# A change to a kernel

A Trainium2 kernel in Tile. Each change is traced through the code before it is run; then its result is given, and at the end why.

## The inputs

From the reference program:

~~~python
D_MODEL = 1024
BATCH = 1
SEQ = 512
DEPTH = 2
HY_WIDTH = D_MODEL // 4
HY_GROUPS = 4
ATT_WIDTH = D_MODEL // 2
ATT_HEADS = 4
ATT_HEAD_DIM = ATT_WIDTH // (2 * ATT_HEADS)
POOL_WINDOWS = (2, 4, 8, 16)
POOL_WIDTH = D_MODEL - HY_WIDTH - ATT_WIDTH
POOL_GROUP = POOL_WIDTH // len(POOL_WINDOWS)
IN_WIDTH = 3 * HY_WIDTH + 3 * ATT_WIDTH + POOL_WIDTH
ROPE_THETA = 500000.0
ROPE_DIM = ATT_HEAD_DIM // 4
Q_BLOCK = 128
HY_EMB = 33
HY_BANDS = (HY_EMB - 1) // 2
HY_FILTER_HIDDEN = 64
HY_DECAY_TARGET = 1e-2
HY_FAST_DECAY = 0.3
HY_SLOW_DECAY = 1.5
HY_SHIFT = 0.0
N_GROUPS = 4
EXPERTS_PER_GROUP = 4
N_EXPERTS = N_GROUPS * EXPERTS_PER_GROUP
TOP_K_IN_GROUP = 2
D_EXPERT = 256
PLE_DIM = 256
LN_EPS = 1e-5
RMS_EPS = 1e-5
DN_ALPHA = (2 * DEPTH) ** 0.25
DN_BETA = (8 * DEPTH) ** -0.25
kernel_name = 'hybrid_hyena_diffattn_pool_hmoe_encoder'
~~~

The reference program's inputs, by name, type and shape:

~~~text
x: float32 [1, 512, 1024]
p: float32 [2, 1, 512, 256]
ln0_g: float32 [1024]
ln0_b: float32 [1024]
w_in: float32 [2, 1024, 2560]
hy_conv_w: float32 [2, 3, 768]
hy_conv_b: float32 [2, 768]
hy_fw1: float32 [2, 33, 64]
hy_fb1: float32 [2, 64]
hy_freq1: float32 [2, 64]
hy_fw2: float32 [2, 64, 64]
hy_fb2: float32 [2, 64]
hy_freq2: float32 [2, 64]
hy_fw3: float32 [2, 64, 512]
hy_bias: float32 [2, 256]
att_lq1: float32 [2, 64]
att_lk1: float32 [2, 64]
att_lq2: float32 [2, 64]
att_lk2: float32 [2, 64]
att_subln_g: float32 [2, 128]
pool_w: float32 [2, 4, 64, 64]
pool_b: float32 [2, 4, 64]
pool_scale: float32 [2, 256]
w_out: float32 [2, 1024, 1024]
ln1_g: float32 [2, 1024]
ln1_b: float32 [2, 1024]
moe_wgc: float32 [2, 1024, 4]
moe_bgc: float32 [2, 4]
moe_wgf: float32 [2, 1024, 16]
moe_bgf: float32 [2, 16]
moe_w1: float32 [2, 16, 1024, 256]
moe_w3: float32 [2, 16, 1024, 256]
moe_w2: float32 [2, 16, 256, 1024]
ple_wg: float32 [2, 1024, 1024]
ple_bg: float32 [2, 1024]
ple_wp: float32 [2, 256, 1024]
ln2_g: float32 [2, 1024]
ln2_b: float32 [2, 1024]
~~~

## The kernel

This version passes the check below. Parts that the changes do not touch are left out, as marked.

~~~python
import contextlib
import math
import numpy as np
import concourse.bass as bass
import concourse.tile as tile
from concourse import mybir
F32 = mybir.dt.float32
F32R = mybir.dt.float32r
BF16 = mybir.dt.bfloat16
I32 = mybir.dt.int32
AF = mybir.ActivationFunctionType
OP = mybir.AluOpType
AX = mybir.AxisListType
PSUM = bass.MemoryType.PSUM
DRAM = bass.MemoryType.DRAM
D = 1024
S = 512
NT = 4
DEPTH = 2
IN_W = 2560
NE = 16
ALPHA = (2 * DEPTH) ** 0.25
LN_EPS = 1e-5
RMS_EPS = 1e-5
MAGIC = 12582912.0
TWO_PI_HI = 6.28125
TWO_PI_LO = 2.0 * math.pi - 6.28125
C_ID = 0
C_TRI = 128
C_ALT = 256
C_COS = 520
C_SIN = 584
C_DESC = 648
C_PINV = 652
C_PW = 684
C_ROW = 686
C_IOTA = 690
C_N = 818
VEC = [
# ... lines 40 to 42 left out
VOFF = {}
# ... lines 44 to 47 left out
NVEC = _o
# ... lines 49 to 110 left out
SLOT = 1056
HALF = 544
def _view(t, shape):
    if len(shape) == 2:
        return t
    letters = "abcdef"[:len(shape) - 1]
    return t.rearrange(f"p ({' '.join(letters)}) -> p {' '.join(letters)}", **dict(zip(letters, shape[1:])))
def flat(t):
    n = len(t.shape) - 1
    if n == 1:
        return t
    letters = " ".join("abcdef"[:n])
    return t.rearrange(f"p {letters} -> p ({letters})")
class Trunk:
    NSLOT = 33
    NHALF = 7
    FSTEPS = (1, 1), (1, 2), (1, 4), (1, 5)
    P_A = 6, 3
    H = 1, 4, 2, 1
    WAIT = [0] * 8
    W = [[3, 3, 1.5, 1.5, 3, 1.5, 1, 1]] * 4
    N = 5, 2, 2, 1
    R = 6,
    E_END = 13
    PLE_AT = 8
    P_END = 5, 3
    P_LN = 16, 2
    P_MOE = 14, 3
    def __init__(self, ctx, tc, A, C, out, dbg=None):
        self.ctx, self.tc, self.nc = ctx, tc, tc.nc
        self.A, self.C, self.out, self.dbg = A, C, out, dbg or {}
        pool = lambda name, bufs=1, **kw: ctx.enter_context(tc.tile_pool(name=name, bufs=bufs, **kw))
# ... lines 143 to 145 left out
        self.slots = pool("slots")
        self.xp = pool("xe", 2)
        self.sm = pool("small", 2)
        self.dp = pool("dram", space=DRAM)
# ... lines 150 to 153 left out
    def s4(self, shape, name, dt=F32):
        n = int(np.prod(shape[1:]))
        return _view(self.slots.tile([128, n], dt, name=name, tag="s4", bufs=self.NSLOT,
                                     padded_shape=[128, SLOT]), shape)
    def s2(self, shape, name, dt=F32):
        n = int(np.prod(shape[1:]))
        return _view(self.slots.tile([128, n], dt, name=name, tag="s2", bufs=self.NHALF,
                                     padded_shape=[128, HALF * 4 // mybir.dt.size(dt)]), shape)
    def ps(self, name):
        return self.pp.tile([128, 512], F32, name=name, tag="bank")
    def dump(self, name, ap):
        if name in self.dbg:
            self.nc.gpsimd.dma_start(self.dbg[name], ap)
    def mm3(self, ps, a, b, start, stop):
        mm = self.nc.tensor.matmul
        mm(ps, a[0], b[0], start=start, stop=False)
        mm(ps, a[0], b[1], start=False, stop=False)
        mm(ps, a[1], b[0], start=False, stop=stop)
    def split(self, hi, lo, src):
        self.nc.scalar.copy(hi, src)
        self.nc.vector.tensor_sub(lo, src, hi.bitcast(F32))
    def add(self, srcs, shape, emit):
        self.units.append((srcs, shape, emit))
    def pump(self, upto_raw, upto_split):
# ... lines 178 to 185 left out
        while self.nsplit <= min(upto_split, self.nraw - 1):
# ... lines 187 to 191 left out
            self.nsplit += 1
    def fill(self, n=1):
        for _ in range(n):
            while self.pos < len(self.units) and not self.work(None):
                pass
        self.credit = 0.0
    def fill_us(self, us):
        self.credit += us
        while self.credit > 0 and self.pos < self.stop:
            self.work(1)
    def work(self, pieces):
        p = self.pos
        if self.cur is None:
            self.pump(p, p)
            self.cur = self.units[p][2](self.parts.pop(p))
            self.fresh = True
        done = 0
        for us in self.cur:
            done += 1
            self.credit -= us
            if self.fresh and us:
                self.fresh = False
                self.pump(p + self.ahead_raw, p + self.ahead_split)
# ... lines 215 to 219 left out
    def row_bcast(self, src, n):
        return bass.AP(tensor=src.tensor, offset=src.offset, ap=[[0, 128], [1, n]])
    def gain(self, g, b):
        out = []
        for src in (g, b):
            t = self.s4([128, 1024], "gain")
            self.nc.sync.dma_start(t, self.row_bcast(src, 1024))
            out.append(t)
        return out
    def rsqrt(self, out, x, scale, eps, n):
        nc = self.nc
        xh = self.sm.tile([128, n], F32, name="rs_x", tag=f"rsx{n}")
        nc.vector.tensor_scalar(xh, x, -0.5 * scale, -0.5 * eps, op0=OP.mult, op1=OP.add)
        half = self.sm.tile([128, n], I32, name="rs_h", tag=f"rsh{n}")
        nc.vector.tensor_scalar(half, xh.bitcast(I32), 1, None, op0=OP.logical_shift_right)
        y = self.sm.tile([128, n], I32, name="rs_y", tag=f"rsy{n}")
        nc.vector.tensor_scalar(y, half, -1.0, 1597463007.0 + 1073741824.0 - 4194304.0, op0=OP.mult, op1=OP.add)
        y = y.bitcast(F32)
        t = self.sm.tile([128, n], F32, name="rs_t", tag=f"rst{n}")
        for step in range(3):
            dst = out if step == 2 else y
            if n == 1:
                nc.vector.scalar_tensor_tensor(t, y, y, xh, op0=OP.mult, op1=OP.mult)
            else:
                nc.vector.tensor_mul(t, y, y)
                nc.vector.tensor_mul(t, t, xh)
            nc.vector.scalar_tensor_tensor(dst, t, 1.5, y, op0=OP.add, op1=OP.mult)
    def behind(self):
        return self.tc.issue_after(self.last) if self.last is not None else contextlib.nullcontext()
    def ln(self, x, y, gb, sums=None, eps=LN_EPS):
        nc = self.nc
        rs = self.sm.tile([128, 1], F32, name="lnrs")
        if sums is None:
            st = self.sm.tile([128, 2, 6], F32, name="bnst")
            nc.vector.bn_stats(st[:, 0], x[:, 0:512])
            nc.vector.bn_stats(st[:, 1], x[:, 512:1024])
            mv = self.sm.tile([128, 2], F32, name="bnmv")
            nc.vector.bn_aggr(mv, st)
            mean, var, scale = mv[:, 0:1], mv[:, 1:2], 1.0
        else:
            mean, var, scale = sums
        nc.vector.scalar_tensor_tensor(y, x, mean, gb[0], op0=OP.subtract, op1=OP.mult)
        self.rsqrt(rs, var, scale, eps, 1)
        self.last = nc.vector.scalar_tensor_tensor(y, y, rs, gb[1], op0=OP.mult, op1=OP.add).ins
    def moments(self, x, sums):
        nc = self.nc
        mean = self.sm.tile([128, 1], F32, name="lnmean", bufs=4)
        neg = self.sm.tile([128, 1], F32, name="lnneg", bufs=4)
        nc.vector.tensor_scalar(neg, sums[:, 0:1], sums[:, 1:2], -1.0 / 1024, op0=OP.add, op1=OP.mult)
        var = self.sm.tile([128, 1], F32, name="lnvar", bufs=4)
        nc.scalar.activation(self.s2([128, 1024], "lnsq", BF16), x, AF.Square, bias=neg, accum_out=var)
        nc.vector.tensor_scalar(mean, neg, -1.0, None, op0=OP.mult)
        return mean, var, 1.0 / 1024
    def transpose_hl(self, src, hi, lo):
        nc = self.nc
        for half in range(2):
            ps = self.ps("tr")
            for k in range(4):
                c = (half * 4 + k) * 128
                nc.tensor.transpose(ps[:, k * 128:(k + 1) * 128], src[:, c:c + 128], self.ident)
            ks = slice(half * 4, half * 4 + 4)
            self.split(hi[:, ks], lo[:, ks], ps.rearrange("p (k n) -> p k n", k=4))
    def stream_tile(self, h, hT, t):
        ts = slice(t * 128, (t + 1) * 128)
        self.transpose_hl(h, hT[0][:, :, ts], hT[1][:, :, ts])
    def new_hT(self):
        return [self.big.tile([128, 8, 512], F32R, name=f"hT{x}", tag="big") for x in range(2)]
    def setup(self):
# ... lines 288 to 294 left out
        self.ones = self.cp.tile([128, 128], F32, name="ones")
        nc.vector.memset(self.ones, 1.0)
        self.tri_b = self.cp.tile([128, 128], BF16, name="tri_b")
        nc.vector.tensor_copy(self.tri_b, cst[:, C_TRI:C_TRI + 128])
        self.ones_b = self.cp.tile([128, 128], BF16, name="ones_b")
        nc.vector.memset(self.ones_b, 1.0)
    def setup_late(self):
# ... lines 302 to 309 left out
        self.vec = self.cp.tile([128, NVEC], F32, name="vec")
        nc.vector.tensor_copy(self.vec, ps[:, :NVEC])
        self.pw = self.cp.tile([128, DEPTH * 2, 128], F32, name="pw")
# ... lines 313 to 319 left out
        for _ in range(2):
            x = self.xp.tile([128, 1024], F32, name="xe", tag="xe")
            nc.vector.memset(x, 0.0)
    def lam(self):
# ... lines 324 to 331 left out
        s = self.sm.tile([128, 2, 2], F32, name="lam_s")
        nc.vector.tensor_reduce(s, lq[:, :, :, 0], axis=AX.X, op=OP.add)
        nc.scalar.activation(s, s, AF.Exp)
        self.nlam = self.cp.tile([128, DEPTH], F32, name="nlam")
# ... lines 336 to 339 left out
    def lam_init(i):
        return 0.8 - 0.6 * math.exp(-0.3 * i)
    def v(self, name, row):
        o = VOFF[name] + row
        return self.vec[:, o:o + 1]
    def filter_hidden(self):
        nc, A = self.nc, self.A
        NP = 516
# ... lines 348 to 359 left out
        for step in (1, 2):
            fr, fb = self.v(f"hy_freq{step}", 0), self.v(f"hy_fb{step}", 0)
            bias = self.sm.tile([128, 1], F32, name="fbias")
            nc.vector.tensor_mul(bias, fr, fb)
            arg = self.hdn
            for h in range(2):
                ps = self.ps("fh")
                hs = slice(h * (NP // 2), (h + 1) * (NP // 2))
                nc.tensor.matmul(ps[:, :NP // 2], w[:k], x[:k, hs], start=True, stop=True)
                if step == 2 and h == 0:
                    arg = self.s2([128, NP], "farg")
                nc.scalar.activation(arg[:, hs], ps[:, :NP // 2], AF.Identity, scale=fr, bias=bias)
# ... lines 372 to 380 left out
    def load_forward(self):
        self.tabf = []
        for b in range(2):
            t = self.s4([128, 2, 512], "tabf")
            self.nc.sync.dma_start(t, self.C["tabf"][b].rearrange("(n p) f -> p n f", p=128))
            self.tabf.append(t)
    def load_inverse(self):
        self.tabi = []
        for b in range(2):
            t = self.s4([128, 4, 258], "tabi")
            self.nc.sync.dma_start(t, self.C["tabi"][b].rearrange("(n p) f -> p n f", p=128))
            self.tabi.append(t)
    def filters(self, i):
# ... lines 394 to 419 left out
        for ct in range(2):
            cs = slice(ct * 128, ct * 128 + 128)
            sq = self.sm.tile([128, 2], F32, name="ksum")
            ed = self.sm.tile([128, 2], F32, name="kend")
# ... lines 424 to 436 left out
            tot = self.sm.tile([128, 1], F32, name="ktot")
            nc.vector.tensor_add(tot, sq[:, 0:1], sq[:, 1:2])
            rs = self.sm.tile([128, 1], F32, name="krs")
# ... lines 440 to 453 left out
    def add_proj_t(self, i, col, evac):
        w = self.A["w_in"][i]
        st = {}
        def emit(q):
            def f(wp):
                if q == 0:
                    st["ps"] = [self.ps("pj") for _ in range(2)]
                for k in range(4):
                    for c in range(2):
                        self.mm3(st["ps"][c], [x[:, k, c * 128:(c + 1) * 128] for x in wp],
                                 [x[:, q * 4 + k] for x in self.hT], q == 0 and k == 0, q == 1 and k == 3)
                    if q == 1 and k == 3:
                        for c in range(2):
                            evac(c, st["ps"][c])
                    yield 1.28
            return f
# ... lines 470 to 475 left out
        def evac(c, ps):
            if c == 0:
                st["o"] = self.hx[part] = self.s4([128, 2, 512], f"hx{part}")
            ct = part * 2 + c
            w = [self.v("hy_conv_w", i * 18 + r * 6 + ct) for r in range(3)]
            o = st["o"][:, c]
            nc.scalar.activation(o, ps, AF.Identity, scale=w[1], bias=self.v("hy_conv_b", i * 6 + ct))
            nc.vector.scalar_tensor_tensor(o[:, 1:], ps[:, :511], w[0], o[:, 1:], op0=OP.mult, op1=OP.add)
            nc.vector.scalar_tensor_tensor(o[:, :511], ps[:, 1:], w[2], o[:, :511], op0=OP.mult, op1=OP.add)
        self.add_proj_t(i, part * 256, evac)
    def hyena_conv(self, i, ct):
# ... lines 487 to 517 left out
        y512 = self.sm.tile([128, 1], F32, name="y512")
# ... lines 519 to 542 left out
    def new_y(self, tile_no, src):
        y = self.s4([128, 2, 512], "YT", F32R)
        self.split(y[:, 0], y[:, 1], src)
        self.YT[tile_no] = y
    def add_pool(self, i):
        def evac(c, ps):
            PD = 16
            u = self.s2([128, 512 + 2 * PD], "pu")
            self.nc.vector.memset(u[:, :PD], 0.0)
            self.nc.vector.memset(u[:, PD + 512:], 0.0)
            self.nc.scalar.copy(u[:, PD:PD + 512], ps)
            self.pu[c] = u
        self.add_proj_t(i, 2304, evac)
    def pool_mix(self, i, c):
        nc = self.nc
        PD = 16
        W = 512 + 2 * PD
# ... lines 560 to 563 left out
        for step in range(1, 2 * c + 2):
            nlo, nhi = lo + r, hi - r
            nxt = self.s2([128, W], "pwin")
            last = step == 2 * c + 1
            p0 = 64 if last else 0
            nc.vector.tensor_add(nxt[p0:, nlo:nhi], win[p0:, nlo - r:nhi - r], win[p0:, nlo + r:nhi + r])
            if last:
# ... lines 571 to 583 left out
        bs = self.sm.tile([128, 1], F32, name="pbs")
# ... lines 585 to 590 left out
    def add_head(self, i, j, before=None):
        w = self.A["w_in"][i]
        st = {"w": []}
        def mms(ps, t, q, wp):
            for k in range(2):
                self.mm3(ps[:, :384], [x[:, q * 2 + k, t * 128:(t + 1) * 128] for x in self.hT],
                         [x[:, k] for x in wp], q == 0 and k == 0, q == 3 and k == 1)
        def emit(q):
            def f(wp):
                st["w"].append(wp)
                if before is not None:
                    if q < 3:
                        yield 0.01
                        return
                    self.new_u()
                    before(0)
                    for t in range(NT):
                        self.stream_tile(self.h[t], self.hT, t)
                        if t + 1 < NT:
                            before(t + 1)
                        ps = self.ps("pj")
                        for n, x in enumerate(st["w"]):
                            mms(ps, t, n, x)
                        self.head_evac(t, ps)
                        yield 15.36 if t == NT - 1 else 0
                    return
                if q == 0:
                    st["ps"] = [self.ps("pj") for _ in range(NT)]
                if q == 3:
                    self.new_u()
                for t in range(NT):
                    mms(st["ps"][t], t, q, wp)
                    if q == 3:
                        self.head_evac(t, st["ps"][t])
                    yield 0.96
            return f
        for q in range(4):
            srcs = [((lambda r, s=s: r[:, :, s * 128:(s + 1) * 128]),
                     w[q * 256:(q + 1) * 256, 768 + s * 512 + j * 128:768 + s * 512 + (j + 1) * 128]
                     .rearrange("(k p) n -> p k n", p=128)) for s in range(3)]
            self.add(srcs, [2, 384], emit(q))
    def new_u(self):
        self.uqk = self.s4([128, NT, 4, 64], "uqk")
        self.uv = self.s2([128, NT, 128], "uv")
    def head_evac(self, t, ps):
        self.nc.scalar.copy(flat(self.uqk[:, t]), ps[:, 0:256])
        self.nc.scalar.copy(self.uv[:, t], ps[:, 256:384])
# ... lines 638 to 673 left out
    def attention(self, i, j):
# ... lines 675 to 677 left out
        def scores(t):
            ts = slice(t * 128, (t + 1) * 128)
            mx = self.sm.tile([128, 2], F32, name="mx")
            sm = self.sm.tile([128, 2], F32, name="smx")
# ... lines 682 to 689 left out
            rs = self.sm.tile([128, 2], F32, name="rsm")
# ... lines 691 to 694 left out
        def transposes(t):
            if t % 2 == 0:
                st["aT"] = [self.s4([128, NT, 256], "aT", F32R) for _ in range(2)]
            p = st.pop(t)
            pt = self.ps("at")
            for k in range(NT):
                nc.tensor.transpose(pt[:, k * 128:(k + 1) * 128], p[:, 0, k * 128:(k + 1) * 128], self.ident)
            hs = slice((t % 2) * 128, (t % 2) * 128 + 128)
            self.split(st["aT"][0][:, :, hs], st["aT"][1][:, :, hs], pt.rearrange("p (k n) -> p k n", k=NT))
        def values(half):
            if half == 0:
                st["o"] = self.ps("ov")
            o = st["o"][:, half * 256:(half + 1) * 256]
            for k in range(NT):
                self.mm3(o, [vh[:, x, k] for x in range(2)], [x[:, k] for x in st["aT"]], k == 0, k == NT - 1)
        W = self.WAIT
# ... lines 711 to 727 left out
        g = self.sm.tile([128, 1], F32, name="sg")
# ... lines 729 to 731 left out
        if j == 3:
            y = self.s4([128, 2, 512], "YT", F32R)
            nc.scalar.activation(y[:, 0], o, AF.Copy, scale=g)
            nc.vector.scalar_tensor_tensor(y[:, 1], o, g, y[:, 0].bitcast(F32), op0=OP.mult, op1=OP.subtract)
        else:
            og = self.s2([128, 512], "og")
            nc.scalar.activation(og, o, AF.Copy, scale=g)
# ... lines 739 to 742 left out
        rs = self.sm.tile([128, NT], F32, name="ors")
# ... lines 744 to 756 left out
    def add_mix(self, i, rows, c, first):
# ... lines 758 to 762 left out
        def emit(n):
            def f(wp):
                if n == 0:
                    st["ps"] = [self.ps("mo") for _ in range(NT)]
                last = n == len(parts) - 1
                for t in range(NT):
                    for k, r in enumerate(parts[n]):
                        y = self.YT[r]
                        self.mm3(st["ps"][t], [y[:, x, t * 128:(t + 1) * 128] for x in range(2)],
                                 [x[:, k] for x in wp], n == 0 and k == 0, last and k == len(parts[n]) - 1)
                    if last:
                        nc.vector.scalar_tensor_tensor(self.h[t][:, cs], self.h[t][:, cs], ALPHA if first else 1.0,
                                                       st["ps"][t], op0=OP.mult, op1=OP.add)
                    yield 0.64 * len(parts[n])
            return f
# ... lines 778 to 780 left out
    def add_last_mix(self, i):
        def emit(wp):
            self.wlast = wp
            yield 0.01
        self.add([(lambda r: r, self.A["w_out"][i][640:768])], [1024], emit)
    def last_mix(self, t):
        y = self.YT[5][0]
        self.lm[t] = [self.ps("mo") for _ in range(2)]
        for c in range(2):
            self.mm3(self.lm[t][c], [y[:, x, t * 128:(t + 1) * 128] for x in range(2)],
                     [x[:, c * 512:(c + 1) * 512] for x in self.wlast], True, True)
    def last_sum(self, t):
        h, rs = self.h[t], self.YT[5][1]
        sums = self.sm.tile([128, 2], F32, name="lnsum", bufs=4)
        with self.behind():
            for c in range(2):
                cs = slice(c * 512, (c + 1) * 512)
                self.nc.vector.scalar_tensor_tensor(h[:, cs], self.lm[t][c], rs[:, t:t + 1], h[:, cs], op0=OP.mult,
                                                    op1=OP.add, accum_out=sums[:, c:c + 1])
            self.sums[t] = self.moments(h, sums)
    def norm1(self, i, t):
        h = self.h[t]
        self.ln(h, h, self.gb, self.sums.pop(t))
        self.nc.gpsimd.dma_start(self.hd[t * 128:(t + 1) * 128], h)
        self.nc.gpsimd.dma_start(self.yd[t * 128:(t + 1) * 128, 512:], h[:, 512:])
        self.dump(f"h1_{i}_{t}", h)
    def gate_weights(self, i):
        nc, A = self.nc, self.A
        raw = self.sm.tile([128, 8, 20], F32, name="gwr", bufs=1)
        nc.sync.dma_start(raw[:, :, 0:4], A["moe_wgc"][i].rearrange("(k p) n -> p k n", p=128))
        nc.sync.dma_start(raw[:, :, 4:20], A["moe_wgf"][i].rearrange("(k p) n -> p k n", p=128))
        gb = self.sm.tile([128, 20], F32, name="gb", bufs=1)
        for src, a, n in ((A["moe_bgc"][i], 0, 4), (A["moe_bgf"][i], 4, 16)):
            nc.sync.dma_start(gb[:, a:a + n], self.row_bcast(src, n))
        gw = self.sm.tile([128, 2, 8, 20], F32R, name="gwhl", bufs=1)
        self.split(gw[:, 0], gw[:, 1], raw)
        self.gate = gw, gb
    def logits(self, half):
        nc = self.nc
        gw, _ = self.gate
        lt = self.ps("lgT")
        hs = slice(half * 256, half * 256 + 256)
        for k in range(8):
            self.mm3(lt[:20, hs], [gw[:, x, k] for x in range(2)], [x[:, k, hs] for x in self.hT], k == 0, k == 7)
        ls = self.sm.tile([128, 256], F32, name="lgs", bufs=1)
        nc.scalar.copy(ls[:20], lt[:20, hs])
        for x in range(2):
            t = half * 2 + x
            nc.tensor.transpose(self.lps[:, t * 20:(t + 1) * 20], ls[:20, x * 128:(x + 1) * 128],
                                self.ident[:20, :20])
    def rt(self, shape, name, dt=F32):
        return self.sm.tile(shape, dt, name="rt_" + name, bufs=1)
    def route(self, i):
        nc = self.nc
        _, gb = self.gate
        rt = self.rt
        lg = rt([128, NT, 20], "lg")
        nc.vector.tensor_add(lg, self.lps[:, 0:80].rearrange("p (t n) -> p t n", t=NT),
                             gb[:, None, :].to_broadcast([128, NT, 20]))
        self.dump(f"lg{i}", lg)
        B4 = [128, NT, 4]
        desc = self.cst[:, None, C_DESC:C_DESC + 4].to_broadcast(B4)
        bc = lambda x: x[:, :, None].to_broadcast(B4)
        red = lambda o, x: nc.vector.tensor_reduce(o, x, axis=AX.X, op=OP.max)
        def first_max(x, m, name):
            red(m, x)
            o = rt(B4, name)
            nc.vector.tensor_tensor(o, x, bc(m), op=OP.is_equal)
            nc.vector.tensor_mul(o, o, desc)
            f = rt([128, NT], name + "f")
            red(f, o)
            nc.vector.tensor_tensor(o, o, bc(f), op=OP.is_equal)
            return o
        e8 = rt([128, 2, NT, 4], "e8")
        m0 = rt([128, NT], "m0")
        og = first_max(lg[:, :, 0:4], m0, "og")
        nc.vector.tensor_sub(e8[:, 0], lg[:, :, 0:4], bc(m0))
        fm = rt([128, NT, 4, 4], "fm")
        nc.vector.tensor_mul(fm, lg[:, :, 4:20].rearrange("p t (g j) -> p t j g", g=4),
                             og[:, :, None, :].to_broadcast([128, NT, 4, 4]))
        nc.vector.tensor_reduce(e8[:, 1], fm, axis=AX.X, op=OP.add)
        m1 = rt([128, NT], "m1")
        red(m1, e8[:, 1])
        nc.vector.tensor_sub(e8[:, 1], e8[:, 1], bc(m1))
        nc.scalar.activation(e8, e8, AF.Exp)
        sg = rt([128, NT], "sg")
        nc.vector.tensor_reduce(sg, e8[:, 0], axis=AX.X, op=OP.add)
        ev = rt([128, 2, NT], "ev")
        o1 = first_max(e8[:, 1], ev[:, 0], "o1")
        x2 = rt(B4, "x2")
        nc.vector.scalar_tensor_tensor(x2, o1, -2.0, e8[:, 1], op0=OP.mult, op1=OP.add)
        o2 = first_max(x2, ev[:, 1], "o2")
        M = rt([128, 2, NT, 4, 4], "M")
        for k, o in enumerate((o1, o2)):
            nc.vector.tensor_mul(M[:, k], og[:, :, :, None].to_broadcast([128, NT, 4, 4]),
                                 o[:, :, None, :].to_broadcast([128, NT, 4, 4]))
        M = self.M = M.rearrange("p k t g j -> p k t (g j)")
        Mb = rt([128, NT, 16], "Mb", BF16)
        nc.vector.tensor_add(Mb, M[:, 0], M[:, 1])
        yield
        rk = self.ps("rk")
        nc.tensor.matmul(rk[:, 0:64], self.tri_b, flat(Mb), start=True, stop=False)
        for t in range(NT - 1):
            n = NT - 1 - t
            nc.tensor.matmul(rk[:, 64 - n * 16:64].rearrange("p (t e) -> p t e", t=n), self.ones_b,
                             Mb[:, t:t + 1].to_broadcast([128, n, 16]), start=False, stop=(t == NT - 2))
        MM = rt([128, 2, NT, 16], "MM")
        nc.vector.tensor_mul(MM, M, rk[:, None, 0:64].to_broadcast([128, 2, 64])
                             .rearrange("p k (t e) -> p k t e", t=NT))
        self.rank = rt([128, 2, NT], "rank")
        nc.vector.tensor_reduce(self.rank, MM, axis=AX.X, op=OP.add)
        own = self.cst[:, C_ROW:C_ROW + 4]
        self.MV = rt([128, 2, NT, 16], "MV", F32R)
        nc.vector.tensor_mul(self.MV, M, own[:, None, :, None].to_broadcast([128, 2, NT, 16]))
        hot = self.one_hots(0, rt)
        self.rows = self.row_table(0, hot, rt)
        for t in range(NT):
            nc.tensor.matmul(rk[:, 64:80], self.ones_b, Mb[:, t], start=(t == 0), stop=(t == NT - 1))
        dn = rt([128, NT], "dn")
        nc.vector.tensor_add(dn, ev[:, 0], ev[:, 1])
        nc.vector.tensor_mul(dn, dn, sg)
        nc.vector.reciprocal(dn, dn)
        wt = rt([128, 2, NT], "wt")
        nc.vector.scalar_tensor_tensor(wt, ev, 1.0 / ALPHA, dn[:, None, :].to_broadcast([128, 2, NT]),
                                       op0=OP.mult, op1=OP.mult)
        self.MW = rt([128, 2, NT, 16], "MW")
        nc.vector.tensor_mul(self.MW, M, wt[:, :, :, None].to_broadcast([128, 2, NT, 16]))
        self.gates = self.gate_table(0, hot, rt)
        self.cnt = rt([128, 17], "cnt", I32)
        nc.vector.tensor_copy(self.cnt[:, 0:16], rk[:, 64:80])
        nc.vector.tensor_reduce(self.cnt[:, 16:17], rk[:, 64:80], axis=AX.X, op=OP.max)
    def one_hots(self, blk, rt):
        nc = self.nc
        rank = self.rank
        if blk:
            rank = rt([128, 2, NT], "rankb")
            nc.vector.tensor_scalar(rank, self.rank, -128.0 * blk, None, op0=OP.add)
        hot = self.s4([128, 2, NT, 128], "hot", F32R)
        for k in range(2):
            nc.vector.tensor_tensor(hot[:, k], self.iota[:, None, :].to_broadcast([128, NT, 128]),
                                    rank[:, k, :, None].to_broadcast([128, NT, 128]), op=OP.is_equal)
        return hot
    def placed(self, hot, values):
        tb = self.ps("tb")
        for k in range(2):
            for t in range(NT):
                self.nc.tensor.matmul(tb[:, 0:16], hot[:, k, t], values[:, k, t], start=(k == 0 and t == 0),
                                      stop=(k == 1 and t == NT - 1))
        return tb[:, 0:16]
    def row_table(self, blk, hot, rt):
        tok = rt([128, 16], f"tok{blk}", I32)
        tb = self.placed(hot, self.MV)
        self.nc.vector.tensor_scalar(tok, tb, float(S), None, op0=OP.add)
        if blk == 0:
            self.own = rt([128, NT], "own")
            self.nc.vector.scalar_tensor_tensor(self.own, self.cst[:, C_DESC:C_DESC + 4], 128.0,
                                                tb[:, NE - 1:NE].to_broadcast([128, NT]), op0=OP.mult, op1=OP.add)
        return tok
    def gate_table(self, blk, hot, rt):
        gate = rt([128, 16], f"gate{blk}")
        self.nc.vector.tensor_copy(gate, self.placed(hot.bitcast(F32), self.MW))
        return gate
    def ple_prep(self, i):
        nc = self.nc
        p = self.s4([128, NT, 256], "p")
        nc.sync.dma_start(p, self.A["p"][i, 0].rearrange("(t p) d -> p t d", p=128))
        self.pT = [self.s4([128, 2, 512], "pT", F32R) for _ in range(2)]
        for k in range(2):
            ps = self.ps("ppt")
            for t in range(NT):
                nc.tensor.transpose(ps[:, t * 128:(t + 1) * 128], p[:, t, k * 128:(k + 1) * 128], self.ident)
            hp = self.s2([128, 512], "hp")
            nc.scalar.activation(hp, ps, AF.Copy, scale=0.5 / ALPHA)
            self.split(self.pT[0][:, k], self.pT[1][:, k], hp)
    def add_pwp(self, i, c):
        cs = slice(c * 512, (c + 1) * 512)
        def emit(wp):
            self.pwp[c] = [self.s4([128, 2, 512], "pwp") for _ in range(2)]
            for t in range(NT):
                ps = self.ps("pw")
                for k in range(2):
                    self.mm3(ps, [x[:, k, t * 128:(t + 1) * 128] for x in self.pT], [x[:, k] for x in wp],
                             k == 0, k == 1)
                self.nc.scalar.copy(self.pwp[c][t // 2][:, t % 2], ps)
                yield 1.28
        self.add([(lambda r: r, self.A["ple_wp"][i][:, cs].rearrange("(k p) n -> p k n", p=128))], [2, 512], emit)
    def ple_tile(self, t, c, ps, o):
        nc = self.nc
        cs = slice(c * 512, (c + 1) * 512)
        nc.vector.tensor_add(o, ps, self.bg[:, cs])
        nc.scalar.activation(o, o, AF.Tanh, scale=0.5)
        nc.vector.scalar_tensor_tensor(o, o, 1.0, self.pwp[c][t // 2][:, t % 2], op0=OP.add, op1=OP.mult)
    def ple_mms(self, ps, t, q, wp):
        for k in range(2):
            self.mm3(ps, [x[:, q * 2 + k, t * 128:(t + 1) * 128] for x in self.hT],
                     [x[:, k] for x in wp], q == 0 and k == 0, q == 3 and k == 1)
    def add_ple(self, i, c):
        nc = self.nc
        cs = slice(c * 512, (c + 1) * 512)
        st = {}
        def evac(t, ps):
            if c == 0:
                o = self.s2([128, 512], "sig")
                self.ple_tile(t, 0, ps, o)
                h = self.h[t][:, cs]
                nc.vector.tensor_add(h, h, o)
                nc.gpsimd.dma_start(self.yd[t * 128:(t + 1) * 128, cs], h)
            else:
                if t % 2 == 0:
                    self.ple1[t // 2] = self.s4([128, 2, 512], "ple1")
                self.ple_tile(t, 1, ps, self.ple1[t // 2][:, t % 2])
        def emit(q):
            def f(wp):
                if q == 0:
                    st["ps"] = [self.ps("pl") for _ in range(NT)]
                for t in range(NT):
                    self.ple_mms(st["ps"][t], t, q, wp)
                    if q == 3:
                        evac(t, st["ps"][t])
                    yield 1.28
            return f
        for q in range(4):
            src = self.A["ple_wg"][i][q * 256:(q + 1) * 256, cs].rearrange("(k p) n -> p k n", p=128)
            self.add([(lambda r: r, src)], [2, 512], emit(q))
    def gather(self, tok):
        x = self.xp.tile([128, 1024], F32, name="xe", tag="xe")
        self.nc.gpsimd.indirect_dma_start(
            out=x, out_offset=None, in_=self.hd[:, :],
            in_offset=bass.IndirectOffsetOnAxis(ap=tok, axis=0), bounds_check=S - 1, oob_is_err=False)
        return x
    def scatter(self, y, row):
        self.nc.gpsimd.indirect_dma_start(
            out=self.yd[:, :], out_offset=bass.IndirectOffsetOnAxis(ap=row, axis=0),
            in_=y, in_offset=None, bounds_check=S - 1, oob_is_err=False, compute_op=OP.add)
    def add_expert_in(self, i, e):
        nc, A = self.nc, self.A
        st = {}
        def emit(q):
            def f(wp):
                if q == 0:
                    st["ps"] = self.ps("e1")
                for k in range(2):
                    self.mm3(st["ps"], [x[:, q * 2 + k] for x in self.xT[e]], [x[:, k] for x in wp],
                             q == 0 and k == 0, q == 3 and k == 1)
                if q == 3:
                    a = self.s2([128, 256], "act")
                    nc.scalar.activation(a, st["ps"][:, 0:256], AF.Silu)
                    nc.vector.tensor_mul(a, st["ps"][:, 256:512], a)
                    self.act[e] = a
                    del self.xT[e]
                yield 1.28
            return f
        for q in range(4):
            srcs = [((lambda r, s=s: r[:, :, s * 256:(s + 1) * 256]),
                     A[("moe_w1", "moe_w3")[s]][i, e, q * 256:(q + 1) * 256].rearrange("(k p) n -> p k n", p=128))
                    for s in range(2)]
            self.add(srcs, [2, 512], emit(q))
    def expert_act(self, e):
        nc = self.nc
        a = self.act.pop(e)
        pt = self.ps("e2")
        for k in range(2):
            nc.tensor.transpose(pt[:, k * 128:(k + 1) * 128], a[:, k * 128:(k + 1) * 128], self.ident)
        aT = self.s2([128, 2, 256], "actT", F32R)
        self.split(aT[:, 0], aT[:, 1], pt[:, 0:256])
        self.actT[e] = aT
    def add_expert_out(self, i, e):
        nc = self.nc
        st = {}
        def emit(k):
            def f(wp):
                aT = self.actT[e]
                if k == 0:
                    st["ps"] = [self.ps("e3") for _ in range(2)]
                for c in range(2):
                    self.mm3(st["ps"][c], [aT[:, x, k * 128:(k + 1) * 128] for x in range(2)],
                             [x[:, c * 512:(c + 1) * 512] for x in wp], k == 0, k == 1)
                if k == 1 and e == NE - 1:
                    self.yl = [self.s4([128, 1024], "yl", F32R) for _ in range(2)]
                    g = self.gates[:, e:e + 1]
                    for c in range(2):
                        hi, lo = (x[:, c * 512:(c + 1) * 512] for x in self.yl)
                        nc.scalar.activation(hi, st["ps"][c], AF.Copy, scale=g)
                        nc.vector.scalar_tensor_tensor(lo, st["ps"][c], g, hi.bitcast(F32), op0=OP.mult,
                                                       op1=OP.subtract)
                    del self.actT[e]
                elif k == 1:
                    y = self.s4([128, 1024], "ye")
                    for c in range(2):
                        nc.scalar.activation(y[:, c * 512:(c + 1) * 512], st["ps"][c], AF.Copy,
                                             scale=self.gates[:, e:e + 1])
                    self.scatter(y, self.rows[:, e:e + 1])
                    del self.actT[e]
                yield 1.28
            return f
        for k in range(2):
            self.add([(lambda r: r, self.A["moe_w2"][i, e, k * 128:(k + 1) * 128])], [1024], emit(k))
    def expert_x(self, e):
        hi, lo = (self.s4([128, 8, 128], "xT", F32R) for _ in range(2))
        self.transpose_hl(self.xe.pop(e), hi, lo)
        self.xT[e] = (hi, lo)
    def overflow(self, i):
        nc, tc = self.nc, self.tc
        cnt = self.cnt
        small = lambda shape, name, dt=F32: self.sm.tile(shape, dt, name="ov_" + name, bufs=1)
        most = nc.values_load(cnt[0:1, 16:17], min_val=0, max_val=S)
        with tc.If(most > 128):
            tabs = []
            for blk in (1, 2, 3):
                hot = self.one_hots(blk, small)
                tabs.append((self.row_table(blk, hot, small), self.gate_table(blk, hot, small)))
            with tc.For_i(0, NE) as e:
                n = nc.values_load(cnt[0:1, bass.ds(e, 1)], min_val=0, max_val=S)
                for blk in (1, 2, 3):
                    with tc.If(n > 128 * blk):
                        self.overflow_block(i, e, tabs[blk - 1])
    def overflow_block(self, i, e, tab):
        nc, A = self.nc, self.A
        idx = self.sm.tile([128, 1], I32, name="ov_idx", bufs=1)
        nc.vector.tensor_copy(idx, tab[0][:, bass.ds(e, 1)])
        gate = self.sm.tile([128, 1], F32, name="ov_g", bufs=1)
        nc.vector.tensor_copy(gate, tab[1][:, bass.ds(e, 1)])
        x = self.gather(idx)
        xT = self.s4([128, 1024], "oxT")
        for half in range(2):
            pt = self.ps("ot")
            for k in range(4):
                c = (half * 4 + k) * 128
                nc.tensor.transpose(pt[:, k * 128:(k + 1) * 128], x[:, c:c + 128], self.ident)
            nc.scalar.copy(xT[:, half * 512:(half + 1) * 512], pt)
        ps = self.ps("oh")
        for k in range(8):
            w = self.s2([128, 512], "ow")
            for s, nm in enumerate(("moe_w1", "moe_w3")):
                nc.sync.dma_start(w[:, s * 256:(s + 1) * 256],
                                  A[nm][i][bass.ds(e, 1), k * 128:(k + 1) * 128].rearrange("o p n -> p (o n)"))
            nc.tensor.matmul(ps, xT[:, k * 128:(k + 1) * 128], w, start=(k == 0), stop=(k == 7))
        a = self.s2([128, 256], "oact")
        nc.scalar.activation(a, ps[:, 0:256], AF.Silu)
        nc.vector.tensor_mul(a, ps[:, 256:512], a)
        p3 = self.ps("oa")
        for k in range(2):
            nc.tensor.transpose(p3[:, k * 128:(k + 1) * 128], a[:, k * 128:(k + 1) * 128], self.ident)
        aT = self.s2([128, 256], "oaT")
        nc.scalar.copy(aT, p3[:, 0:256])
        y = xT
        for c in range(2):
            po = self.ps("oy")
            for k in range(2):
                w = self.s2([128, 512], "ow2")
                nc.sync.dma_start(w, A["moe_w2"][i][bass.ds(e, 1), k * 128:(k + 1) * 128, c * 512:(c + 1) * 512]
                                  .rearrange("o p n -> p (o n)"))
                nc.tensor.matmul(po, aT[:, k * 128:(k + 1) * 128], w, start=(k == 0), stop=(k == 1))
            nc.scalar.activation(y[:, c * 512:(c + 1) * 512], po, AF.Copy, scale=gate)
        self.scatter(y, idx)
    def load_stream(self):
        nc = self.nc
        for t in range(NT):
            self.h[t] = self.s4([128, 1024], "h")
            nc.gpsimd.dma_start(self.h[t], self.yd[t * 128:(t + 1) * 128])
        self.hotT = self.s2([128, NT, 128], "hotT", F32R)
        nc.vector.tensor_tensor(self.hotT, self.iota[:, None, :].to_broadcast([128, NT, 128]),
                                self.own[:, :, None].to_broadcast([128, NT, 128]), op=OP.is_equal)
    def add_second(self):
        for t in range(NT):
            h = self.h[t][:, 512:]
            self.nc.vector.tensor_add(h, h, self.ple1[t // 2][:, t % 2])
    def tail_sum(self, t):
        nc = self.nc
        h = self.h[t]
        sums = self.sm.tile([128, 2], F32, name="lnsum", bufs=4)
        with self.behind():
            for c in range(2):
                cs = slice(c * 512, (c + 1) * 512)
                ps = self.ps("el")
                for x in range(2):
                    nc.tensor.matmul(ps, self.hotT[:, t], self.yl[x][:, cs], start=(x == 0), stop=(x == 1))
                nc.vector.scalar_tensor_tensor(h[:, cs], h[:, cs], 1.0, ps, op0=OP.mult, op1=OP.add,
                                               accum_out=sums[:, c:c + 1])
            self.sums[t] = self.moments(h, sums)
    def finish(self, i, t):
        if t == 0:
            self.last = None
            self.tail_sum(0)
        if t + 1 < NT:
            self.tail_sum(t + 1)
        self.ln(self.h[t], self.h[t], self.gb, self.sums.pop(t), LN_EPS / ALPHA ** 2)
        self.dump(f"h2_{i}_{t}", self.h[t])
    def plan(self, i):
        m = self.marks = getattr(self, "marks", {})
        here = lambda name: m.__setitem__((i, name), len(self.units))
        self.add_head(i, 0, before=lambda t: self.start_norm(i, t))
        self.add_hyena(i, 2)
        self.add_hyena(i, 1)
        self.add_hyena(i, 0)
        self.add_pool(i)
        here("pool")
        self.add_head(i, 1)
        here("head1")
        self.add_mix(i, (0, 1, 6, 7), 0, True)
        self.add_head(i, 2)
        here("head2")
        self.add_mix(i, (0, 1, 6, 7), 1, True)
        self.add_head(i, 3)
        here("head3")
        for c in range(2):
            self.add_mix(i, (2, 3, 4), c, False)
        here("mix")
        self.add_last_mix(i)
        here("last")
        self.add_pwp(i, 0)
        self.add_pwp(i, 1)
        here("pwp")
        self.add_ple(i, 0)
        here("ple")
        for e in range(NE):
            if e == NE - 1:
                self.add_expert_out(i, e - 1)
            self.add_expert_in(i, e)
            if 0 < e < NE - 1:
                self.add_expert_out(i, e - 1)
            if e == self.PLE_AT:
                self.add_ple(i, 1)
        self.add_expert_out(i, NE - 1)
    def start_norm(self, i, t):
        if i == 0:
            with self.behind():
                self.ln(self.h[t], self.h[t], self.gb)
            self.dump(f"h0_{t}", self.h[t])
        else:
            self.finish(i - 1, t)
    def fill_to(self, i, name):
        while self.pos < self.marks[i, name]:
            self.fill(1)
    def layer(self, i):
        nc, A = self.nc, self.A
        self.YT, self.hx, self.pu, self.lm = {}, {}, {}, {}
        self.stop = self.marks[i, "mix"]
        self.fill(4)
        self.ahead_raw, self.ahead_split = self.P_A
        self.last = None
        if i == 0:
            self.setup_late()
            fh = self.filter_hidden()
            next(fh)
            self.fill(2)
            next(fh)
            self.load_forward()
            self.fill(2)
            f = self.filters(0)
            next(f)
            next(f)
            self.fill(1)
            next(f)
            next(f)
            self.lam()
        else:
            self.fill(2)
            self.load_forward()
            self.fill(3)
        v = self.hx[2]
        nc.vector.tensor_mul(v, v, self.hx[1])
        conv = [self.hyena_conv(i, c) for c in range(2)]
        self.load_inverse()
        self.gate_weights(i)
        each = lambda: [next(c, None) for c in conv]
        each()
        self.fill(1)
        self.head_post()
        each()
        self.fill_us(self.H[0])
        each()
        self.fill_us(self.H[1])
        self.head_transpose()
        self.fill_us(self.H[2])
        each()
        self.fill_us(self.H[3])
        each()
        self.fill_to(i, "pool")
        pools = [self.pool_mix(i, c) for c in range(2)]
        extra = {(0, 1): pools[0], (0, 2): pools[0], (0, 4): pools[1], (0, 5): pools[1]}
        if i + 1 < DEPTH:
            f = self.filters(i + 1)
            extra.update({k: f for k in self.FSTEPS})
        heads = [self.attention(i, j) for j in range(4)]
        next(heads[0])
        for j in range(4):
            for n in range(1, 9):
                self.fill_us(self.W[j][n - 1])
                if n == 6 and j < 3:
                    self.fill_to(i, f"head{j + 1}")
                    self.head_post()
                next(heads[j], None)
                if (j, n) in extra:
                    next(extra[j, n], None)
                if n == 6 and j < 3:
                    self.head_transpose()
                if n == 7 and j < 3:
                    next(heads[j + 1])
                if (j, n) == (2, 3):
                    self.ple_prep(i)
        self.ahead_raw, self.ahead_split = self.P_LN
        self.fill_to(i, "last")
        self.stop = self.marks[i, "pwp"]
        self.gb = self.gain(A["ln1_g"][i], A["ln1_b"][i])
        self.bg = self.s4([128, 1024], "bg")
        nc.sync.dma_start(self.bg, self.row_bcast(A["ple_bg"][i], 1024))
        self.lps = self.ps("lg")
        self.last = None
        for t in range(2):
            self.last_mix(t)
            self.last_sum(t)
        self.norm1(i, 0)
        for t in range(NT):
            self.fill_us(self.N[t])
            if t + 2 < NT:
                self.last_mix(t + 2)
            self.stream_tile(self.h[t], self.hT, t)
            if t + 2 < NT:
                self.last_sum(t + 2)
            if t + 1 < NT:
                self.norm1(i, t + 1)
            if t % 2:
                self.logits(t // 2)
        self.fill_to(i, "pwp")
        self.stop = self.marks[i, "ple"]
        r = self.route(i)
        next(r)
        self.fill_us(self.R[0])
        for _ in r:
            pass
        self.xe, self.xT, self.act, self.actT = {}, {}, {}, {}
        self.ahead_raw, self.ahead_split = self.P_MOE
        for e in range(2):
            self.xe[e] = self.gather(self.rows[:, e:e + 1])
        self.fill_to(i, "ple")
        self.expert_x(0)
        for e in range(NE):
            if e == NE - 1:
                self.fill(2)
                self.overflow(i)
                self.load_stream()
            self.fill(2)
            if e + 2 < NE:
                self.xe[e + 2] = self.gather(self.rows[:, e + 2:e + 3])
            if e == self.E_END:
                self.gb = self.gain(A["ln2_g"][i], A["ln2_b"][i])
                self.ahead_raw, self.ahead_split = self.P_END
            if e + 1 < NE:
                self.expert_x(e + 1)
            self.fill(2)
            if 0 < e < NE - 1:
                self.fill(2)
            self.expert_act(e)
            if e == self.PLE_AT:
                self.fill(4)
        self.add_second()
        self.fill(2)
    def build(self):
        nc, A = self.nc, self.A
        for i in range(DEPTH):
            self.plan(i)
        self.h = []
        for t in range(NT):
            x = self.s4([128, 1024], "h")
            nc.sync.dma_start(x, A["x"][0, t * 128:(t + 1) * 128])
            self.h.append(x)
            if t == 0:
                self.cst = self.cp.tile([128, C_N], F32, name="cst")
                nc.sync.dma_start(self.cst, self.C["cst"])
                self.gb = self.gain(A["ln0_g"], A["ln0_b"])
                self.pump(0, -1)
        self.setup()
        self.hT = self.new_hT()
        self.hd = self.dp.tile([S, 1024], F32, name="hd")
        self.yd = self.dp.tile([S, 1024], F32, name="yd")
        for i in range(DEPTH):
            self.layer(i)
        for t in range(NT):
            self.finish(DEPTH - 1, t)
            nc.sync.dma_start(self.out[0, t * 128:(t + 1) * 128], self.h[t])
def trunk_kernel(tc, args, consts, out, dbg=None):
    from contextlib import ExitStack
    with ExitStack() as ctx:
        k = Trunk(ctx, tc, args, consts, out, dbg)
        k.build()
_INS = ['x', 'p', 'ln0_g', 'ln0_b', 'w_in', 'hy_conv_w', 'hy_conv_b', 'hy_fw1', 'hy_fb1', 'hy_freq1',
        'hy_fw2', 'hy_fb2', 'hy_freq2', 'hy_fw3', 'hy_bias', 'att_lq1', 'att_lk1', 'att_lq2', 'att_lk2',
        'att_subln_g', 'pool_w', 'pool_b', 'pool_scale', 'w_out', 'ln1_g', 'ln1_b', 'moe_wgc', 'moe_bgc',
        'moe_wgf', 'moe_bgf', 'moe_w1', 'moe_w3', 'moe_w2', 'ple_wg', 'ple_bg', 'ple_wp', 'ln2_g', 'ln2_b']
def kernel(**inputs):
    import concourse.bacc as _bacc
    from concourse.bass_utils import run_bass_kernel_spmd as _run
    nc = _bacc.Bacc("TRN2", target_bir_lowering=False, num_devices=1)
    arrays, args, cons = {}, {}, {}
    for name in _INS:
        a = np.ascontiguousarray(inputs[name])
        arrays[f"in_{name}_dram"] = a
        args[name] = nc.dram_tensor(f"in_{name}_dram", a.shape, mybir.dt.from_np(a.dtype), kind="ExternalInput").ap()
    for name, a in constants().items():
        arrays[f"c_{name}_dram"] = a
        cons[name] = nc.dram_tensor(f"c_{name}_dram", a.shape, mybir.dt.from_np(a.dtype), kind="ExternalInput").ap()
    out = nc.dram_tensor("out_0_dram", (1, S, D), F32, kind="ExternalOutput").ap()
    with tile.TileContext(nc) as tc:
        trunk_kernel(tc, args, cons, out)
    r = _run(nc, [arrays], core_ids=[0])
    return r.results[0]["out_0_dram"]
~~~

## The check

Each version is built for the chip and then run in the instruction-level simulator with its race detector on. The run must end, and the outputs must be finite and agree with the reference within bounds. A version can fail by a data race, a semaphore race, a deadlock, NaN or inf, wrong values, a read of memory that it has not written, or a refusal by the build. The simulator fills memory that was never written with NaN and refuses most reads of bytes that still belong to an earlier tile. Tile gives a tile its slot at its first write; tiles of one tag take their slots in the order in which the code first writes them, while other ready work may be reordered; a deadlock over slots is found when the kernel is built.

## Change 1, to the kernel above

~~~diff
--- before.py
+++ after.py
@@ -1002,8 +1002,9 @@
         for q in range(4):
             src = self.A["ple_wg"][i][q * 256:(q + 1) * 256, cs].rearrange("(k p) n -> p k n", p=128)
             self.add([(lambda r: r, src)], [2, 512], emit(q))
-    def gather(self, tok):
-        x = self.xp.tile([128, 1024], F32, name="xe", tag="xe")
+    def gather(self, tok, x=None):
+        if x is None:
+            x = self.xp.tile([128, 1024], F32, name="xe", tag="xe")
         self.nc.gpsimd.indirect_dma_start(
             out=x, out_offset=None, in_=self.hd[:, :],
             in_offset=bass.IndirectOffsetOnAxis(ap=tok, axis=0), bounds_check=S - 1, oob_is_err=False)
@@ -1100,7 +1101,9 @@
         nc.vector.tensor_copy(idx, tab[0][:, bass.ds(e, 1)])
         gate = self.sm.tile([128, 1], F32, name="ov_g", bufs=1)
         nc.vector.tensor_copy(gate, tab[1][:, bass.ds(e, 1)])
-        x = self.gather(idx)
+        x = self.s4([128, 1024], "ox")
+        nc.vector.memset(x, 0.0)
+        self.gather(idx, x)
         xT = self.s4([128, 1024], "oxT")
         for half in range(2):
             pt = self.ps("ot")
@@ -1318,7 +1321,6 @@
         for e in range(NE):
             if e == NE - 1:
                 self.fill(2)
-                self.overflow(i)
                 self.load_stream()
             self.fill(2)
             if e + 2 < NE:
@@ -1333,9 +1335,11 @@
                 self.fill(2)
             self.expert_act(e)
             if e == self.PLE_AT:
+                self.overflow(i)
                 self.fill(4)
+        self.fill(1)
         self.add_second()
-        self.fill(2)
+        self.fill(1)
     def build(self):
         nc, A = self.nc, self.A
         for i in range(DEPTH):
~~~

### Trace

1. The diff, hunk by hunk.
- `gather`: optional destination `x`; without it, tag "xe" (pool `xp`, 2 slots) as before.
- `overflow_block`: gathers into a new `s4` tile "ox" (tag "s4", 33 slots), zeroed by a VectorE `memset`.
- `layer`: `self.overflow(i)` leaves trip e=15.
- `layer`: it enters trip e=8 (`PLE_AT`), after `expert_act(8)`, before `fill(4)`. Touches `yd`, `hd`, tags "s4", "s2", "bank".
- `layer`: `fill(2)` splits around `add_second()`; touches `h`, `yl`, "e3" banks.

2. Unit position at the new call. `plan` orders in0, then in_e, out_(e-1) for e=1..14, `add_ple(i, 1)` after out7, then out14, in15, out15. Trip 0 fills 2+2 = in0. Trip 1 fills 6 = in1, out0. Trip 8 fills in8, out7, so `overflow` stands before the four ple units. Trip 15: out14, `load_stream`, in15. Total 4+14×6+4+2+4+2 = 100, against 64+32+4 = 100 units. No "e1", "e3" or "pl" group is open at the call.

3. Tag "xe". At trip 8, `xe[10]` is gathered and `expert_x(9)` has popped `xe[9]`; one slot stays live across the block. The block no longer takes this tag, so the two slots alternate as before: 9, 10, 11.

4. Who writes "ox" before the transposes read it? `nc.vector.memset(x, 0.0)` covers [128, 1024]; rows skipped by `bounds_check=S - 1` hold 0. VectorE on fp32 SBUF is legal; its predecessor writes `ov_g`, another tile. Memset, gather and transposes share one tile, and Tile orders them.

5. Inputs and names. `cnt`, `rank`, `MV`, `MW` come from `route`, before trip 0; `hd` comes from `norm1`. `self.own` is written only under `if blk == 0`, and the block uses 1, 2, 3 with "ov_" names, so `load_stream` still reads the value from `route`.

6. Does a later plain write to `yd` erase an overflow add? Columns 512: are written in `norm1`. Columns 0:512 are written in `evac` under `if c == 0`, emitted by `fill_to(i, "ple")` before trip 0. The units after the call have c=1 and write only `ple1`. The scatters of experts 8..14 use `compute_op=OP.add`. The Trainium skill, DMA: Bandwidth & Descriptors, warns that an accumulating DMA loses a write landing between its read and write. `yd` is a tile of `dp`, every scatter names `self.yd[:, :]`, and the If block is scheduled as a unit, so these accesses are ordered. Only the summation order moves.

7. Do slots suffice inside the block? Tiles live across it keep their slots throughout.
"s4" live outside: `hT` is tag "big"; `xT[9]` 2, `pwp[1]` 2, `bg` 1, at least 5. The old `h` tiles were last read at ple c=0 and are replaced in `load_stream`; ln1 gains are dead. Weight lookahead is `P_MOE` = 14 raw, 3 split. If each raw unit takes one slot and each split two, with the current unit this is at most 14+8 = 22, total about 27. The block needs "ox" and "oxT" together (`y = xT`), after three "hot" tiles each consumed in turn: about 29 of 33. The steady loop already holds four "xT", "ye" and the same lookahead. The allocation in `pump` and `work` is left out, so this count is an estimate, not a closure.
"s2" (7): `actT[8]` is live; "ow", "oact", "oaT", "ow2" are each read before far successors are needed; one "ow" suffices per k.
"bank": none held outside by step 2, since `route` finished with `lps` and `rk`; the block's groups close in sequence.

8. The split `fill`. First `fill(1)` emits out15 k=0: `mm3` into two "e3" banks, `start` at k == 0, reading `actT[15]`. `add_second` runs on VectorE: `h[:, 512:] += ple1`, SBUF only, with `h` from `load_stream` and `ple1` from trip 8. It touches no bank of the open group. Second `fill(1)` emits k=1 and `yl`. `pump` calls shift past `add_second`, which allocates nothing; `ple1` is released one unit later in program order. `tail_sum` follows both.

9. The removed call. `load_stream` reads `yd` after out14's scatter through the same tile dependency. Expert 15's overflow rows are added at trip 8, its first block through `hotT` and `yl`. The block runs only if `most > 128`; 1024 assignments over 16 experts average 64.

10. Weighing. No certain fault appears. The possible one is a build-time slot deadlock on "s4", with lookahead 14 held across the If; step 7 leaves a margin of about four. The riskiest new access is the transpose of "ox", closed by `nc.vector.memset(x, 0.0)`. The forecast is a pass.

Verdict before the run: it passes the check (chance of passing: 77 in 100).

### Result

The version deadlocked.

~~~text
DeadlockException: Deadlock detected!
Tile sg_7741 (needed by I-7742, InstTensorScalarPtr from kernel.py::729) is waiting for a slot of tag 'sg' (without tag= or offset=, a tile's tag is its name) of pool 'small' (bufs=2); all of that tag's slots are held by sg_6867, sg_7297.
Tile xe_5069 (needed by I-5072, InstDMACopy from kernel.py::1008) is waiting for a slot of tag 'xe' (without tag= or offset=, a tile's tag is its name) of pool 'xe' (bufs=2); all of that tag's slots are held by xe_4328, xe_4955.
Tile ow_4563 (needed by I-4431, BassTileConditionalBlock from kernel.py::1088) is waiting for a slot of tag 's2' of pool 'slots' (bufs=7); only 1 of that tag's slots is held (by actT_4414), but this control-flow block can't start until as many are free as its body uses.
If the tiles on a line above must be live at the same time, raise bufs= for their tag or give some of them another tag.
  line 1388, in kernel: with tile.TileContext(nc) as tc:
~~~

## Trying a fix

The third line of the message is the root: the conditional block I-4431 needs 's2' slots, `bufs=7`, and one is held by actT_4414. Its body draws "ow", "oact", "oaT" and "ow2" from that tag, likely filling all seven slots. Moving `self.overflow(i)` into trip 8 set this off: `expert_act(8)` has just written `actT[8]`, whose reader, out8, follows in9, behind the block. The act tile of in9 queues behind the block's tiles of the same tag. The xe and sg lines are later work stuck behind it. Calling before `expert_act(8)` fails too, since `act[8]` is then live. At the old place out14 precedes in15, leaving the tag empty. A repair must supply such a gap: run out8 before the block, in `plan` and `layer` alike. A larger `NHALF` could simply let the body use more.

~~~diff
--- before.py
+++ after.py
@@ -1201,7 +1201,8 @@
                 self.add_expert_out(i, e - 1)
             self.add_expert_in(i, e)
-            if 0 < e < NE - 1:
+            if 0 < e < NE - 1 and e != self.PLE_AT + 1:
                 self.add_expert_out(i, e - 1)
             if e == self.PLE_AT:
+                self.add_expert_out(i, e)
                 self.add_ple(i, 1)
         self.add_expert_out(i, NE - 1)
@@ -1332,8 +1333,9 @@
                 self.expert_x(e + 1)
             self.fill(2)
-            if 0 < e < NE - 1:
+            if 0 < e < NE - 1 and e != self.PLE_AT + 1:
                 self.fill(2)
             self.expert_act(e)
             if e == self.PLE_AT:
+                self.fill(2)
                 self.overflow(i)
                 self.fill(4)
~~~

Out8 now reads `actT[8]` before the block, so no listed "s2" tile is live across it. Units still total 100: trip 8 gains two, trip 9 loses two. The risk is "s4": 11 raw tiles, three split pairs, `xT[9]`, `pwp[1]` and `bg` hold about 22 of 33 slots, and the body writes at most nine tiles, about 31. Next-layer filter tiles in left-out lines could exceed that, but the message named no "s4" shortage. A pass is likelier. Chance of passing: 80 in 100.

The patched version passed the check.

The run confirms that the build now orders every instruction and that the outputs pass; nothing ran on a chip. The patch cures the fault for the check. It gives up the separation between `expert_act(8)` and out8, where the four units of `add_ple(i, 1)` and the four of in9 stood. "A repair must supply such a gap" is too strong: a body that used fewer "s2" slots would do too. The "s4" count of 22 guesses at left-out lines of `pump`; the `NHALF` remark is untested.

## Why change 1 failed

The rule comes from the message: a control-flow block cannot start until as many slots of a tag are free as its body uses.

Each `overflow_block` makes 14 "s2" tiles (8 "ow", "oact", "oaT", 4 "ow2") against `NHALF = 7`, and six free slots were too few.

That out8 stands after the block in the code does not by itself close the cycle, since ready work may be reordered. Its "e3" tiles share tag "bank" with the block's tiles, so they are first written after them. The block waits for the slot, and the slot waits for those matmuls.

Before the change, `if e == NE - 1:` in `plan` and the first `fill(2)` of trip 15 consumed `actT[14]` ahead of the block.

On a chip. The build stops while the instructions are being ordered, so no program exists and nothing reaches a chip.

The trace in hindsight. Step 7 was right that "`actT[8]` is live" and went wrong with "one "ow" suffices per k". It found the held tile, then assumed that slots inside the If are taken one by one, as in straight-line code. Step 6 had already treated the block as one scheduled unit.

The printed code showed 14 "s2" tiles per `overflow_block` against 7 slots, and `actT[8]` read only by units after the block. Step 9 examined the removed call without noting what the order of out14 and in15 protected.

Step 7's "about 29 of 33" used the same model. The body makes 9 "s4" tiles (three "hot", three "ox", three "oxT"), and the step reserved 2 slots for it. The "s4" deadlock ranked in step 10 is not in the message, and the patched version, which also runs the block under the `P_MOE` lookahead, builds.

The unit count of 100 in step 2 is right. The remark on `most > 128` in step 9 does not bear on a build-time deadlock.

To carry over. When a `tc.If` or loop block is moved, list for each tag the tiles live across the new position and compare the free slots with what the body uses. A body that cycles through all slots of a tag tolerates no live tile of that tag that it does not itself use and whose reader is held behind the block.
